# A change to a kernel

A Trainium2 kernel in raw Bass. Each change is traced through the code before it is run; then its result is given, and at the end why.

## The inputs

From the reference program:

~~~python
D_MODEL = 1024
BATCH = 1
SEQ = 512
DEPTH = 1
DEC_BATCH = 8
DEC_SEQ = 1
PAST_LEN = 4096
PAGE_SIZE = 128
ATT_GROUPS = ((128, 1), (512, 4), (2048, 16))
HEADS_PER_GROUP = 4
HEAD_DIM = 64
N_ATT_GROUPS = len(ATT_GROUPS)
N_ATT_HEADS = N_ATT_GROUPS * HEADS_PER_GROUP
ATT_OUT = HEADS_PER_GROUP * HEAD_DIM
QKV_GROUP = 3 * ATT_OUT
Q_BLOCK = 128
SSM_WIDTH = D_MODEL // 2
SSM_GROUP_CH = 16
SSM_GROUPS = SSM_WIDTH // SSM_GROUP_CH
SSM_STATE = 64
DT_MIN = 1e-3
DT_MAX = 1e-1
MEM_TOKENS = 256
MEM_HEADS = 4
MEM_HEAD_DIM = D_MODEL // 8
MEM_WIDTH = MEM_HEADS * MEM_HEAD_DIM
N_BRANCHES = 3
SSM_COL = N_ATT_GROUPS * QKV_GROUP
MEMQ_COL = SSM_COL + SSM_WIDTH
GATE_COL = MEMQ_COL + MEM_WIDTH
IN_COLS = GATE_COL + N_BRANCHES * D_MODEL
MOE_GROUPS = 4
EXPERTS_PER_GROUP = 8
N_EXPERTS = MOE_GROUPS * EXPERTS_PER_GROUP
TOP_K = 2
D_EXPERT = D_MODEL // 2
MOE_BLOCK = 128
RMS_EPS = 1e-6
kernel_name = 'hybrid_dilated_s5_hmoe_decode_step'
~~~

The reference program's inputs, by name, type and shape:

~~~text
x_prompt: float32 [1, 512, 1024]
x_sample: float32 [8, 1, 1024]
cache_swa0_k: float32 [1, 8, 128, 4, 64]
cache_swa0_v: float32 [1, 8, 128, 4, 64]
cache_swa1_k: float32 [1, 8, 512, 4, 64]
cache_swa1_v: float32 [1, 8, 512, 4, 64]
cache_swa2_k: float32 [1, 8, 2048, 4, 64]
cache_swa2_v: float32 [1, 8, 2048, 4, 64]
cache_mem_k: float32 [1, 8, 256, 4, 128]
cache_mem_v: float32 [1, 8, 256, 4, 128]
state_ssm_re: float32 [1, 8, 32, 64]
state_ssm_im: float32 [1, 8, 32, 64]
mem_prompt: float32 [1, 256, 1024]
norm1: float32 [1, 1024]
w_in: float32 [1, 1024, 6400]
lam_re: float32 [1, 32, 64]
lam_im: float32 [1, 32, 64]
log_dt: float32 [1, 32]
ssm_b_re: float32 [1, 32, 64, 16]
ssm_b_im: float32 [1, 32, 64, 16]
ssm_c_re: float32 [1, 32, 16, 64]
ssm_c_im: float32 [1, 32, 16, 64]
ssm_d: float32 [1, 512]
w_glu: float32 [1, 512, 512]
b_glu: float32 [1, 512]
w_att_out: float32 [1, 256, 1024]
w_ssm_out: float32 [1, 512, 1024]
w_mem_out: float32 [1, 512, 1024]
w_o: float32 [1, 1024, 1024]
norm_mem: float32 [1, 1024]
w_mk: float32 [1, 1024, 512]
w_mv: float32 [1, 1024, 512]
norm2: float32 [1, 1024]
w_grp: float32 [1, 1024, 4]
b_grp: float32 [1, 4]
w_exp: float32 [1, 1024, 32]
b_exp: float32 [1, 32]
w1: float32 [1, 32, 1024, 512]
w3: float32 [1, 32, 1024, 512]
w2: float32 [1, 32, 512, 1024]
norm_f: float32 [1024]
~~~

## The kernel

This version passes the check below. Parts that the changes do not touch are left out, as marked.

~~~python
from contextlib import ExitStack
import concourse.bass as bass
import numpy as np
from concourse import mybir
F32 = mybir.dt.float32
U32 = mybir.dt.uint32
I32 = mybir.dt.int32
ALU = mybir.AluOpType
ACT = mybir.ActivationFunctionType
AX = mybir.AxisListType.X
P = 128
D = 1024
KT = D // P
SEQ, NB = 512, 8
TOK = SEQ + NB
HALF = TOK // 2
NCLS = 4
WINDOWS = (128, 512, 2048)
DILS = (1, 4, 16)
NG, NH, DH = 3, 4, 64
ATT = NH * DH
SSMW, SG, SCH, SST = 512, 32, 16, 64
NJ = SG * SST // P
CH = 8
NCH = SEQ // CH
YC = NCH + NB
XC = YC + NB
LEVELS = 6
MEM, MH, MD = 256, 4, 128
NE, NGRP, EPG, FE = 32, 4, 8, 512
FT = FE // P
CAP = 64
MAXP = -(-TOK // CAP)
NT = 5
ROWS = (P, P, P, P, NB)
EPS = 1e-6
BIG = 1e30
ATT_SCALE = DH ** -0.5
MEM_SCALE = MD ** -0.5
TWO_PI = 2 * np.pi
ROUND = 1.5 * 2.0 ** 23
PI_A = 6.28125
PI_B = float(np.float32(np.floor((TWO_PI - PI_A) * 2 ** 22) / 2 ** 22))
PI_C = float(np.float32(TWO_PI - PI_A - PI_B))
T_QKV, T_MQ = 4, 22
N_PROJ, N_MEMT, N_GATE = 26, 8, 24
N_FIRST = N_PROJ + N_MEMT
KB = 256
XN = 13
PROJ = 30
RING = 83
S5 = 91
MK = 187
TOTAL_KB = 207
WBUF = (S5 + 48, S5)
CONSTS = (("ident", P), ("triu", P), ("ones", P), ("smask", CH), ("esel", NB), ("rev4", NGRP),
          ("rev32", NE), ("yrow", NE), ("slot", CAP), ("tokid", NT), ("valid", NT),
          ("passes", MAXP), ("decbias", NG * P), ("eps", 1))
NCONST = sum(n for _, n in CONSTS)
def slope(h):
    return float(2.0 ** (-8.0 * (h + 1) / (NG * NH)))
def wait_from(eng, s, n):
    if n > 0:
        eng.wait_ge(s, n)
def build(nc, t):
    with ExitStack() as ctx:
        arena = ctx.enter_context(nc.sbuf_tensor("arena", [P, TOTAL_KB * KB], F32))
        bank = ctx.enter_context(nc.psum_tensor("bank", [P, 8, 512], F32))
        gather_rows = ctx.enter_context(nc.sbuf_tensor("gather_rows", [CAP, NE], U32))
        gather_cur = ctx.enter_context(nc.sbuf_tensor("gather_cur", [CAP, 2], U32))
        y_rows = ctx.enter_context(nc.sbuf_tensor("y_rows", [P, 2, NT], U32))
        n_pass = ctx.enter_context(nc.sbuf_tensor("n_pass", [1, 1], I32))
        def sem(name):
            return ctx.enter_context(nc.semaphore(name))
        def view(lo, dims):
            n = int(np.prod(dims))
            assert lo + n <= TOTAL_KB * KB, (lo, dims)
            v = arena[:, lo:lo + n]
            if len(dims) > 1:
                names = "abcd"[:len(dims)]
                v = v.rearrange(f"p ({' '.join(names)}) -> p {' '.join(names)}",
                                **dict(zip(names, dims)))
            return v
        def at(kb, *dims):
            return view(int(round(kb * KB)), dims)
        top = [0]
        def keep(*dims):
            v = view(top[0], dims)
            top[0] += int(np.prod(dims))
            assert top[0] <= XN * KB
            return v
# ... lines 92 to 100 left out
        dec_cols = keep(N_PROJ, NB)
# ... lines 102 to 110 left out
        xn = at(XN, KT, TOK)
        proj = at(PROJ, N_PROJ, TOK)
        ring = [at(RING, KT, P), at(RING + 4, KT, P)]
# ... lines 114 to 137 left out
        memn = at(MK, KT, MEM)
        mkv = at(MK + 8, 2 * MH, MEM)
        mk_rows = at(MK + 12, 2, MH * MD)
        mv_rows = at(MK + 16, 2, MH * MD)
        gates = at(S5, N_GATE, TOK)
# ... lines 143 to 178 left out
        def rt(*dims):
            v = view((PROJ + 40) * KB + rtop[0], dims)
            rtop[0] += int(np.prod(dims))
            assert rtop[0] <= 12 * KB
            return v
# ... lines 184 to 189 left out
        chosen, count, over = rt(NT, NE), rt(NE), rt(MAXP)
# ... lines 191 to 204 left out
        yk = [[at(PROJ + 20 + 8 * b + 4 * k, D) for k in range(2)] for b in range(2)]
        fin = [at(PROJ + 52 + 4 * b, D) for b in range(2)]
        names = ("cst", "ssmp", "x", "mem", "win0", "win1", "small", "wglu", "dist0", "kdec0", "kdec1",
                 "vdec0", "vdec1", "wout", "wo", "xr", "gain2", "gainf", "dt", "lrdt", "trig", "sq", "ss",
                 "rms", "xn", "mn", "tile", "evac", "vchain", "achain", "cplx", "job", "jobfree", "toep",
                 "ucomb", "sprev", "states", "yadd", "z", "ssm", "krows", "kout", "krest", "out", "S", "T", "nmax",
                 "exp", "pn", "PT", "ptc", "O", "oc", "gevac", "mS", "mnmax", "mexp", "mpn", "mPT", "mptc",
                 "mO", "moc", "dprod", "dkdone", "dcopy", "drow", "dnmax", "dexp", "dpd", "dback", "dbackc",
                 "dvdone", "doc", "Pj", "Pfree", "merged", "wo_mm", "h", "hss", "hrms", "hn", "hnout", "ht",
                 "hnT", "lg", "gmax", "gexp", "chosen", "rank", "rtab", "npass", "hot", "idxmm", "idx", "xg0",
                 "xg1", "cur", "xt", "xc", "gu", "sg", "hid", "ht2", "hT", "y", "yc", "yo0", "yo1", "w13_0", "w13_1", "w2_0",
                 "w2_1", "yk0", "yk1", "fsum", "fadd", "yrow", "fss", "frms", "fin", "fout0", "fout1")
        s = {n: sem("s_" + n) for n in names + ("held",)}
        block = ctx.enter_context(nc.Block())
        class Jobs:
            def __init__(self):
                self.n = 0
            def take_pe(self, pe):
                wait_from(pe, s["jobfree"], self.n - 3)
                self.n += 1
                return bank[:, 4 + (self.n - 1) % 4, :]
            def take_act(self, act):
                act.wait_ge(s["job"], self.n + 1)
                self.n += 1
                return bank[:, 4 + (self.n - 1) % 4, :]
        J_ST = NJ * 2 // 4
        J_K = SG // 4
        J_UC = 4 * CH // 4
        J_U = -(-SG // 6)
        J_X = 2 * 3
        J_Y = SG // 4
        J_YT = 4 * 2
        J_GLU = 4 * 2
        E_ST = J_ST
        E_K = E_ST + J_K
        E_UC = E_K + J_UC
        E_U = E_UC + J_U
        E_X = E_U + J_X
        E_Y = E_X + J_Y
        E_YT = E_Y + J_YT
        E_GLU = E_YT + J_GLU
        J_KV = NG * 2 * NCLS
        E_KV = E_GLU + J_KV
        E_KVD = E_KV + NG
        E_MEM = E_KVD + 4
        KV = [(g, kv, r) for g in range(NG) for kv in (0, 1) for r in range(NCLS)]
        @block.sync
        def _(sp):
            def load_expert(u, e, n):
                w13, w2 = wb[u]
                sp.wait_ge(s["gu"], n * 2 + 2)
                for i, name in enumerate(("w1", "w3")):
                    sp.dma_start(w13[:, i], t[name][bass.ds(e, 1)].rearrange(
                        "o (p k) f -> p (o k) f", p=P)).then_inc(s[f"w13_{u}"], 16)
                sp.wait_ge(s["y"], n * 2 + 2)
                sp.dma_start(w2, t["w2"][bass.ds(e, 1)].rearrange(
                    "o (q p j) d -> p (o q) j d", q=2, p=P)).then_inc(s[f"w2_{u}"], 16)
            sp.dma_start(ssm_in, t["ssm_in"]).then_inc(s["ssmp"], 16)
            sp.dma_start(xn, t["xT"]).then_inc(s["x"], 16)
            sp.dma_start(cst, t["consts"]).then_inc(s["cst"], 16)
            with sp.Fori(0, (N_FIRST + N_GATE) // 2) as i2:
                for u in range(2):
                    sp.wait_ge(s["tile"], i2 * 2 + (u + 1))
                    sp.dma_start(ring[u], t["w_stream"][bass.ds(i2 * 2 + u, 1)].rearrange(
                        "o p k c -> (o p) k c")).then_inc(s[f"win{u}"], 16)
            sp.wait_ge(s["moc"], 4 * MH)
            for b in range(2):
# ... lines 272 to 323 left out
                else:
                    sp.dma_start(t["y_sample"], fin[T % 2][0:NB, :]).then_inc(s[f"fout{T % 2}"], 16)
            sp.wait_ge(s["fout0"], 3 * 16)
            sp.wait_ge(s["fout1"], 2 * 16)
        @block.gpsimd
        def _(pool):
            for dst, name in ((b_in, "b_in"), (c_in, "c_in"), (h0, "h0")):
                pool.dma_start(dst, t[name]).then_inc(s["small"], 16)
            pool.dma_start(memn, t["memT"]).then_inc(s["mem"], 16)
            for dst, name in ((gain1, "gain1"), (gain_mem, "gain_mem"), (ssm_d, "ssm_d"), (b_glu, "b_glu"),
                              (dist12, "dist12"), (w_route, "w_route")):
                pool.dma_start(dst, t[name]).then_inc(s["small"], 16)
            pool.dma_start(b_route, t["b_route"].partition_broadcast(P)).then_inc(s["small"], 16)
            pool.wait_ge(s["tile"], 2 + 2)
            with pool.Fori(0, NB) as b:
                for g in range(NG):
                    n = (WINDOWS[g] - 1) * ATT
                    for kv in "kv":
                        src = t[f"cache_swa{g}_{kv}"][bass.ds(b, 1)].rearrange("o m c -> o (m c)")
                        dst = t[f"sample_swa{g}_{kv}"][bass.ds(b, 1)].rearrange("o m c -> o (m c)")
                        pool.dma_start(dst[:, 0:n].rearrange("o (q x) -> (o q) x", q=16),
                                       src[:, ATT:ATT + n].rearrange("o (q x) -> (o q) x", q=16)
                                       ).then_inc(s["out"], 16)
            pool.wait_ge(s["job"], E_K)
            pool.memset(ucomb, 0.0).then_inc(s["ucomb"], 1)
            pool.wait_ge(s["evac"], N_PROJ + 2)
            pool.wait_ge(s["ucomb"], 1)
            for k in range(CH):
                lo = (k % NCLS) * P + k // NCLS
                pool.tensor_copy(ucomb[:, :, k, 0:NCH], proj[:, 0:4, lo:lo + P - 1:2]).then_inc(s["ucomb"], 1)
            pool.tensor_copy(ucomb[:, :, 0, NCH:YC], proj[:, 0:4, SEQ:TOK]).then_inc(s["ucomb"], 1)
            pool.tensor_copy(ucomb[:, :, CH - 1, YC:XC], proj[:, 0:4, SEQ:TOK]).then_inc(s["ucomb"], 1)
            pool.wait_ge(s["tile"], 2 + N_FIRST)
            pool.dma_start(w_glu, t["w_glu"]).then_inc(s["wglu"], 16)
            pool.wait_ge(s["states"], 3)
# ... lines 359 to 362 left out
            for g in range(NG):
                for kv, name in ((0, "k"), (1, "v")):
                    pool.wait_ge(s["krows"], 2 * g + kv + 1)
                    src = k_rows[g % 2] if kv == 0 else v_rows[:, g]
                    keep_rows = min(WINDOWS[g], SEQ)
                    a0 = (SEQ - keep_rows) // NCLS
                    pool.dma_start(t[f"prompt_swa{g}_{name}"].rearrange("(a r) c -> a r c", r=NCLS),
                                   src[a0:P]).then_inc(s["kout"], 16)
            pool.wait_ge(s["krows"], 2 * NG + 1)
            for g in range(NG):
                for kv, name in ((0, "k"), (1, "v")):
                    pool.dma_start(t[f"sample_swa{g}_{name}"][:, WINDOWS[g] - 1, :], kv_dec[0:NB, g, kv, :]
                                   ).then_inc(s["krest"], 16)
            pool.wait_ge(s["krows"], 2 * NG + 2)
            pool.dma_start(t["prompt_mem_v"].rearrange("(k p) c -> p k c", p=P), mv_rows).then_inc(s["krest"], 16)
            pool.wait_ge(s["krows"], 2 * NG + 3)
            pool.dma_start(t["prompt_mem_k"].rearrange("(k p) c -> p k c", p=P), mk_rows).then_inc(s["krest"], 16)
            pool.wait_ge(s["hnout"], 16 * NT)
            pool.wait_ge(s["npass"], 1)
            n_p = pool.value_load(n_pass[0:1, 0:1], min_val=1, max_val=MAXP)
            with pool.Fori(0, n_p) as p:
                pool.wait_ge(s["idx"], p + 1)
                pool.sem_inc(s["held"], 1)
                with pool.Fori(0, NE // 2) as e2:
# ... lines 387 to 391 left out
                        pool.sem_inc(s["held"], 1)
# ... lines 393 to 401 left out
                    pool.sem_inc(s["held"], 1)
# ... lines 403 to 411 left out
        def _(pe):
# ... lines 413 to 423 left out
            last.then_inc(s["ss"], 1)
            for k in range(KT):
                pe.wait_ge(s["sq"], KT + k + 1)
                last = pe.matmul(bank[:, 6, 0:MEM], ones, sqm[:, k, :], start=k == 0, stop=k == KT - 1)
            last.then_inc(s["ss"], 1)
            pe.wait_ge(s["xn"], KT)
            with pe.Fori(0, N_PROJ // 2) as i2:
                for u in range(2):
                    pe.wait_ge(s[f"win{u}"], i2 * 16 + 16)
                    pe.wait_ge(s["evac"], i2 * 2 + (u + 1))
                    for k in range(KT):
                        for h in range(2):
                            last = pe.matmul(bank[:, 2 * u + h, 0:HALF], ring[u][:, k, :],
                                             xn[:, k, h * HALF:(h + 1) * HALF],
                                             start=k == 0, stop=k == KT - 1)
                    last.then_inc(s["tile"], 1)
            pe.wait_ge(s["mn"], KT)
            with pe.Fori(0, N_MEMT // 2) as i2:
                for u in range(2):
                    pe.wait_ge(s[f"win{u}"], i2 * 16 + 16 * (N_PROJ // 2 + 1))
                    pe.wait_ge(s["evac"], i2 * 2 + (N_PROJ + u + 1))
                    for k in range(KT):
                        last = pe.matmul(bank[:, 2 * u, 0:MEM], ring[u][:, k, :], memn[:, k, :],
                                         start=k == 0, stop=k == KT - 1)
                    last.then_inc(s["tile"], 1)
            jobs = Jobs()
            pe.wait_ge(s["cplx"], 1)
            for ri in range(2):
                for j4 in range(NJ // 4):
                    b = jobs.take_pe(pe)
                    for q in range(4):
# ... lines 455 to 485 left out
                    for j in range(j0, min(j0 + 6, NJ)):
                        for o in (0, 64):
                            last = pe.matmul(b[o:o + 64, (j - j0) * XC:(j - j0 + 1) * XC],
                                             state_in[:, ri, j, o:o + 64], uch[:, 2 * j + o // 64, :],
                                             start=True, stop=True, skip_group_check=True)
                    last.then_inc(s["job"], 1)
            pe.wait_ge(s["toep"], CH)
            pe.wait_ge(s["sprev"], 3)
            for j4 in range(NJ // 4):
                for odd in range(2):
                    b = jobs.take_pe(pe)
                    o = 64 * odd
                    for q in range(4):
# ... lines 499 to 539 left out
            def gate_tile(i):
                wait_from(pe, s["gevac"], i)
                n = N_FIRST + i
                pe.wait_ge(s[f"win{n % 2}"], 16 * (n // 2 + 1))
                for k in range(KT):
                    for h in range(2):
                        last = pe.matmul(bank[:, h, 0:HALF], ring[n % 2][:, k, :],
                                         xn[:, k, h * HALF:(h + 1) * HALF], start=k == 0, stop=k == KT - 1)
                last.then_inc(s["tile"], 1)
            def scores(it):
                r, h = divmod(it, NH)
                o, q = 64 * (h % 2), h // 2
                wait_from(pe, s["T"], it)
                for g in range(NG):
                    keys = proj[o:o + 64, T_QKV + 6 * g + 2 + q, 0:SEQ] if g == 0 else \
                        proj[o:o + 64, T_QKV + 6 * g + 2 + q, r * P:(r + 1) * P]
                    out = bank[:, 2, :] if g == 0 else bank[:, 3, (g - 1) * P:g * P]
                    last = pe.matmul(out, proj[o:o + 64, T_QKV + 6 * g + q, r * P:(r + 1) * P], keys,
                                     start=True, stop=True)
                last.then_inc(s["S"], 1)
            pe.wait_ge(s["jobfree"], E_MEM)
            pe.wait_ge(s["evac"], 2 + N_FIRST)
            scores(0)
            for it in range(NCLS * NH):
                r, h = divmod(it, NH)
                gate_tile(it)
                pe.wait_ge(s["pn"], it + 1)
                wait_from(pe, s["ptc"], it)
                for q in range(6):
                    last = pe.transpose(bank[:, 4 + q // 4, q % 4 * P:(q % 4 + 1) * P], pr[:, q * P:(q + 1) * P],
                                        ident)
                last.then_inc(s["PT"], 1)
                if it + 1 < NCLS * NH:
                    scores(it + 1)
                pe.wait_ge(s["ptc"], it + 1)
                wait_from(pe, s["oc"], it)
                o = 64 * (h % 2)
                for q in range(6):
# ... lines 578 to 581 left out
            def mem_scores(it):
                r, h = divmod(it, MH)
                wait_from(pe, s["mexp"], it - 1)
                pe.matmul(bank[:, 2 + it % 2, 0:MEM], proj[:, T_MQ + h, r * P:(r + 1) * P], mkv[:, h, :],
                          start=True, stop=True).then_inc(s["mS"], 1)
            pe.wait_ge(s["ptc"], NCLS * NH)
            pe.wait_ge(s["oc"], NCLS * NH)
            pe.wait_ge(s["T"], NCLS * NH)
# ... lines 590 to 727 left out
                pe.sem_inc(s["held"], 1)
# ... lines 729 to 735 left out
                        pe.sem_inc(s["held"], 1)
# ... lines 737 to 768 left out
        def _(act):
            act.sem_inc(s["evac"], 2)
# ... lines 771 to 773 left out
            act.wait_ge(s["ssmp"], 16)
            act.activation(par[:, 0], ssm_in[:, 2], ACT.Exp).then_inc(s["dt"], 1)
            act.wait_ge(s["lrdt"], 1)
            act.activation(par[:, 2], par[:, 1], ACT.Exp).then_inc(s["dt"], 1)
            act.wait_ge(s["lrdt"], 2)
            act.activation(par[:, 5], par[:, 4], ACT.Sin).then_inc(s["trig"], 1)
            act.activation(par[:, 6], par[:, 4], ACT.Sin, scale=0.5).then_inc(s["trig"], 1)
            act.wait_ge(s["cst"], 16)
            act.wait_ge(s["ss"], 1)
            for h in range(2):
                act.activation(rms[:, h * HALF:(h + 1) * HALF], bank[:, h, 0:HALF], ACT.Sqrt, bias=eps_ap,
                               scale=1.0 / D).then_inc(s["rms"], 1)
            act.wait_ge(s["ss"], 2)
            act.activation(rmsm, bank[:, 6, 0:MEM], ACT.Sqrt, bias=eps_ap, scale=1.0 / D).then_inc(s["rms"], 1)
            with act.Fori(0, N_PROJ // 2) as i2:
                for u in range(2):
                    act.wait_ge(s["tile"], i2 * 2 + (u + 3))
                    dst = proj[:, bass.ds(i2 * 2 + u, 1), :].rearrange("p o (h t) -> p (o h) t", h=2)
                    act.activation(dst, bank[:, 2 * u:2 * u + 2, 0:HALF], ACT.Copy).then_inc(s["evac"], 1)
            with act.Fori(0, N_MEMT // 2) as i2:
                for u in range(2):
                    act.wait_ge(s["tile"], i2 * 2 + (N_PROJ + u + 3))
                    act.activation(mkv[:, bass.ds(i2 * 2 + u, 1), :].rearrange("p o t -> p (o t)"),
                                   bank[:, 2 * u, 0:MEM], ACT.Copy).then_inc(s["evac"], 1)
            jobs = Jobs()
            for ri in range(2):
                for j4 in range(NJ // 4):
                    b = jobs.take_act(act)
                    act.activation(state_in[:, ri, j4 * 4:j4 * 4 + 4, :].rearrange("p a b -> p (a b)"), b, ACT.Copy
                                   ).then_inc(s["jobfree"], 1)
# ... lines 804 to 822 left out
            for ri in range(2):
                for j0 in range(0, NJ, 6):
                    b = jobs.take_act(act)
                    n = min(6, NJ - j0)
                    act.activation(xst[:, ri, j0:j0 + n, :].rearrange("p a b -> p (a b)"), b[:, 0:n * XC], ACT.Copy
                                   ).then_inc(s["jobfree"], 1)
            act.wait_ge(s["sprev"], 3)
            for j4 in range(NJ // 4):
                for odd in range(2):
                    b = jobs.take_act(act)
                    for q in range(4):
                        g = 2 * (j4 * 4 + q) + odd
                        last = act.activation(ytok[0:YC, :, g * SCH:(g + 1) * SCH],
# ... lines 836 to 858 left out
            for g, kv, r in KV:
# ... lines 860 to 862 left out
                dst = k_rows[g % 2][:, r, :] if kv == 0 else v_rows[:, g, r, :]
                act.activation(dst, b[:, 0:ATT], ACT.Copy).then_inc(s["jobfree"], 1)
                if r == NCLS - 1:
                    act.wait_ge(s["jobfree"], jobs.n)
# ... lines 867 to 873 left out
            for kv in (1, 0):
                for m in range(2):
                    b = jobs.take_act(act)
                    act.activation((mv_rows if kv else mk_rows)[:, m, :], b, ACT.Copy).then_inc(s["jobfree"], 1)
                act.wait_ge(s["jobfree"], jobs.n)
                act.sem_inc(s["krows"], 1)
            def gate_out(i):
                act.wait_ge(s["tile"], 2 + N_FIRST + i + 1)
                act.activation(gates[:, i, :].rearrange("p (h t) -> p h t", h=2), bank[:, 0:2, 0:HALF], ACT.Exp,
                               scale=-1.0).then_inc(s["gevac"], 1)
            act.wait_ge(s["kout"], 16 * (2 * NG))
            for it in range(NCLS * NH):
                act.wait_ge(s["nmax"], it + 1)
                wait_from(act, s["PT"], it)
                act.activation(pr, sc, ACT.Exp, bias=stat[:, 2 * (it % 2) + 1:2 * (it % 2) + 2], scale=ATT_SCALE,
                               accum_out=stat[:, 8 + it % 2:9 + it % 2]).then_inc(s["exp"], 1)
                gate_out(it)
                act.wait_ge(s["PT"], it + 1)
                wait_from(act, s["O"], it)
                act.activation(prT[:, 0:512], bank[:, 4, :], ACT.Copy)
                act.activation(prT[:, 512:768], bank[:, 5, 0:256], ACT.Copy).then_inc(s["ptc"], 1)
            for it in range(NCLS * MH):
                act.wait_ge(s["mnmax"], it + 1)
                wait_from(act, s["mPT"], it - 1)
                if it == 0:
                    act.wait_ge(s["PT"], NCLS * NH)
                act.activation(pm[it % 2], bank[:, 2 + it % 2, 0:MEM], ACT.Exp,
                               bias=stat[:, 16 + it % 2:17 + it % 2], scale=MEM_SCALE,
                               accum_out=stat[:, 18 + it % 2:19 + it % 2]).then_inc(s["mexp"], 1)
                if it % 2 == 0:
                    gate_out(NCLS * NH + it // 2)
                act.wait_ge(s["mPT"], it + 1)
                wait_from(act, s["mO"], it - 1)
                act.activation(pmT[it % 2], bank[:, 4 + it % 2, 0:MEM], ACT.Copy).then_inc(s["mptc"], 1)
            act.wait_ge(s["dnmax"], 2)
            act.activation(dsc[0:64].rearrange("p a b -> p (a b)"), dsc[0:64].rearrange("p a b -> p (a b)"),
                           ACT.Exp, bias=stat[0:64, 25:26], scale=ATT_SCALE, accum_out=stat[0:64, 26:27]
                           ).then_inc(s["dexp"], 1)
            act.activation(dm[0:32, :], bank[0:32, 5, 0:MEM], ACT.Exp, bias=stat[0:32, 29:30], scale=MEM_SCALE,
                           accum_out=stat[0:32, 30:31]).then_inc(s["dexp"], 1)
            act.wait_ge(s["dback"], 1)
            act.activation(dpT.rearrange("p a b -> p (a b)"), bank[:, 4, 0:NG * 64], ACT.Copy).then_inc(s["dbackc"], 1)
            act.activation(dmT.rearrange("p a b -> p (a b)"), bank[:, 5, 0:64], ACT.Copy).then_inc(s["dbackc"], 1)
            act.activation(dpn[0:NB].rearrange("p a b -> p (a b)"), bank[0:NB, 7, 0:NG * 64], ACT.Copy
                           ).then_inc(s["dbackc"], 1)
# ... lines 919 to 924 left out
            for T in range(NT):
                n = ROWS[T]
                act.activation(stat[0:n, 37 + T:38 + T], stat[0:n, 32 + T:33 + T], ACT.Sqrt, bias=eps_ap[0:n],
                               scale=1.0 / D).then_inc(s["hrms"], 1)
            for T in range(NT):
                n = ROWS[T]
# ... lines 931 to 936 left out
                act.activation(hnT[T % 2][:, 4:8, 0:n],
                               bank[:, 2 * (T % 2) + 1, :].rearrange("p (k a) -> p k a", k=4)[:, :, 0:n],
                               ACT.Copy).then_inc(s["hnT"], 1)
            act.wait_ge(s["gmax"], 1)
            act.activation(ex4.rearrange("p a b -> p (a b)"), ex4.rearrange("p a b -> p (a b)"), ACT.Exp
                           ).then_inc(s["gexp"], 1)
            act.wait_ge(s["gmax"], 2)
            act.activation(r5[5], r5[4], ACT.Exp).then_inc(s["gexp"], 1)
            act.wait_ge(s["npass"], 1)
            act.wait_ge(s["lg"], NT)
            n_p = act.value_load(n_pass[0:1, 0:1], min_val=1, max_val=MAXP)
            with act.Fori(0, n_p) as p:
                with act.Fori(0, NE // 2) as e2:
                    for u in range(2):
# ... lines 951 to 955 left out
                        act.wait_ge(s[f"yo{u}"], (p * (NE // 2) + e2) * 16 + 16)
                        act.activation(y_sb[u], bank[:, 6 + u, :], ACT.Copy).then_inc(s["yc"], 1)
                        act.wait_ge(s["yc"], step + (u + 3))
                        act.wait_ge(s["fsum"], p * NT + NT)
                        act.dma_start(t["y_slots"][bass.ds(e2 * 2 + u, 1)].rearrange(
                            "a c (q d) -> (a q) c d", q=2), y_sb[u]).then_inc(s[f"yo{u}"], 16)
            for T in range(NT):
# ... lines 963 to 969 left out
                act.activation(stat[0:n, 47 + T:48 + T], stat[0:n, 42 + T:43 + T], ACT.Sqrt, bias=eps_ap[0:n],
                               scale=1.0 / D).then_inc(s["frms"], 1)
        @block.vector
        def _(dve):
            TT, TS, STT = dve.tensor_tensor, dve.tensor_scalar, dve.scalar_tensor_tensor
            chain = [0]
            def then(*ins):
                for i in ins:
                    i.then_inc(s["vchain"], 1)
                chain[0] += len(ins)
                dve.wait_ge(s["vchain"], chain[0])
# ... lines 981 to 996 left out
            lim = float(np.float32(3.1415925))
            TS(red, red, lim, -lim, ALU.min, ALU.max).then_inc(s["lrdt"], 1)
            dve.wait_ge(s["x"], 16)
            for k in range(KT):
                TT(sq[:, k, :], xn[:, k, :], xn[:, k, :], ALU.mult).then_inc(s["sq"], 1)
            dve.wait_ge(s["mem"], 16)
            for k in range(KT):
                TT(sqm[:, k, :], memn[:, k, :], memn[:, k, :], ALU.mult).then_inc(s["sq"], 1)
            dve.wait_ge(s["small"], 160)
            dve.wait_ge(s["rms"], 2)
            then(dve.reciprocal(rms, rms))
            for k in range(KT):
                STT(out=xn[:, k, :], in0=xn[:, k, :], scalar=gain1[:, k:k + 1], in1=rms, op0=ALU.mult,
                    op1=ALU.mult).then_inc(s["xn"], 1)
            dve.wait_ge(s["rms"], 3)
            then(dve.reciprocal(rmsm, rmsm))
            for k in range(KT):
                STT(out=memn[:, k, :], in0=memn[:, k, :], scalar=gain_mem[:, k:k + 1], in1=rmsm, op0=ALU.mult,
                    op1=ALU.mult).then_inc(s["mn"], 1)
            ar, ai, cosm = par[:, 8], par[:, 9], par[:, 10]
            t1, t2, den, nr, zr, zi = (par[:, i] for i in range(11, 17))
# ... lines 1018 to 1027 left out
            then(TT(zi, zi, den, ALU.mult))
            def cmul(out, a, b, shape, tmp=None, neg_im=False):
                n = int(np.prod(shape))
                names = "abcd"[:len(shape)]
                flat = f"p ({' '.join(names)}) -> p {' '.join(names)}"
                u, v = (x[:, 0:n] for x in (tmp or ctmp))
                if len(shape) > 1:
                    u, v = (x.rearrange(flat, **dict(zip(names, shape))) for x in (u, v))
                then(TT(u, a[1], b[1], ALU.mult), TT(out[0], a[0], b[0], ALU.mult),
                     TT(v, a[0], b[1], ALU.mult), TT(out[1], a[1], b[0], ALU.mult))
                if neg_im:
                    then(TT(out[0], out[0], u, ALU.subtract),
                         STT(out=out[1], in0=out[1], scalar=-1.0, in1=v, op0=ALU.mult, op1=ALU.subtract))
                else:
                    then(TT(out[0], out[0], u, ALU.subtract), TT(out[1], out[1], v, ALU.add))
            def ri(x, *idx):
                return [x[(slice(None), i) + idx] for i in range(2)]
            def wide(x, axis, shape):
                return x.unsqueeze(axis).to_broadcast([P] + list(shape))
# ... lines 1047 to 1060 left out
            cmul(ri(ba), [wide(x, 3, full) for x in ri(rpw)], [wide(x, 2, full) for x in ri(bbar)], full)
            dve.sem_inc(s["cplx"], 1)
            then(*[dve.tensor_copy(x, wide(y, 2, full)) for x, y in zip(ri(brep), ri(bbar))])
            full = (NJ, CH + 1, SCH)
            cmul(ri(cw), [wide(x, 3, full) for x in ri(pw)], [wide(x, 2, full) for x in ri(c_in)], full, neg_im=True)
            dve.sem_inc(s["cplx"], 1)
            dve.wait_ge(s["evac"], 2 + N_PROJ)
            dve.tensor_copy(dec_cols, proj[:, :, SEQ:TOK]).then_inc(s["dprod"], 1)
            dve.wait_ge(s["jobfree"], E_K)
            dve.wait_ge(s["cst"], 16)
            for k in range(CH):
                w = (CH - k) * SCH
                sm = c["smask"][:, k:k + 1]
                if k == 0:
                    TS(toep, kern, sm, None, ALU.mult).then_inc(s["toep"], 1)
                else:
                    dve.wait_ge(s["toep"], k)
# ... lines 1078 to 1095 left out
            dve.tensor_copy(sprev[:, :, :, NCH:YC], h0).then_inc(s["sprev"], 1)
            for i in range(2):
                last = dve.tensor_copy(sprev[:, i, :, 1:NCH], xst[:, i, :, 0:NCH - 1])
            last.then_inc(s["sprev"], 1)
            for i in range(2):
                dve.tensor_copy(st_prompt[:, i, :], xst[:, i, :, NCH - 1]).then_inc(s["states"], 1)
            for ct in range(4):
                dve.wait_ge(s["jobfree"], E_Y + 2 * (ct + 1))
                STT(out=ycol[:, ct, :], in0=proj[:, ct, :], scalar=ssm_d[:, ct:ct + 1], in1=ycol[:, ct, :],
                    op0=ALU.mult, op1=ALU.add).then_inc(s["yadd"], 1)
            for ct in range(4):
                dve.wait_ge(s["jobfree"], E_YT + 2 * (ct + 1))
                TT(ssmT[:, ct, :], zcol[:, ct, :], glu[:, ct, :], ALU.mult).then_inc(s["ssm"], 1)
            dve.wait_ge(s["kout"], 16 * (2 * NG))
            dve.wait_ge(s["dist0"], 16)
            def o_copy(it):
                r, h = divmod(it, NH)
                o = 64 * (h % 2)
                dve.wait_ge(s["O"], it + 1)
                dve.tensor_copy(attT[o:o + 64, h // 2, r * P:(r + 1) * P], bank[o:o + 64, 6, 0:P]
                                ).then_inc(s["oc"], 1)
            for it in range(NCLS * NH):
                r, h = divmod(it, NH)
                mx, nm, dn, rd = (stat[:, i:i + 1] for i in (2 * (it % 2), 2 * (it % 2) + 1, 8 + it % 2, 10 + it % 2))
                dve.wait_ge(s["S"], it + 1)
                wait_from(dve, s["exp"], it)
                sl = -slope(h) / ATT_SCALE
                STT(out=sc[:, 0:512], in0=dist0[:, r, :], scalar=sl, in1=bank[:, 2, :], op0=ALU.mult,
# ... lines 1124 to 1129 left out
                then(dve.tensor_reduce(mx, sc, AX, ALU.max))
                TS(nm, mx, -ATT_SCALE, None, ALU.mult).then_inc(s["nmax"], 1)
                if it:
                    o_copy(it - 1)
                dve.wait_ge(s["exp"], it + 1)
                then(dve.reciprocal(rd, dn))
                TS(pr, pr, rd, None, ALU.mult).then_inc(s["pn"], 1)
            o_copy(NCLS * NH - 1)
            def mo_copy(it):
                r, h = divmod(it, MH)
                dve.wait_ge(s["mO"], it + 1)
                dve.tensor_copy(memT[:, h, r * P:(r + 1) * P], bank[:, 6 + it % 2, 0:P]).then_inc(s["moc"], 1)
            for it in range(NCLS * MH):
                b = it % 2
                mx, nm, dn, rd = (stat[:, i:i + 1] for i in (20 + b, 16 + b, 18 + b, 22 + b))
                dve.wait_ge(s["mS"], it + 1)
                then(dve.tensor_reduce(mx, bank[:, 2 + b, 0:MEM], AX, ALU.max))
                wait_from(dve, s["mexp"], it - 1)
                TS(nm, mx, -MEM_SCALE, None, ALU.mult).then_inc(s["mnmax"], 1)
                if it:
                    mo_copy(it - 1)
                dve.wait_ge(s["mexp"], it + 1)
                then(dve.reciprocal(rd, dn))
                TS(pm[b], pm[b], rd, None, ALU.mult).then_inc(s["mpn"], 1)
            mo_copy(NCLS * MH - 1)
            dve.wait_ge(s["dprod"], 1)
            six = dec_cols[:, T_QKV:T_MQ, :].rearrange("p (g x) b -> p g x b", g=NG)
            TT(newprod, six[:, :, 0:2, :], six[:, :, 2:4, :], ALU.mult).then_inc(s["dprod"], 1)
            then(dve.memset(ds_k, 0.0), dve.memset(zero, 0.0), dve.memset(dsc, 0.0))
            dve.wait_ge(s["dkdone"], NB)
# ... lines 1160 to 1171 left out
            then(dve.tensor_reduce(stat[0:64, 24:25], dsc[0:64].rearrange("p a b -> p (a b)"), AX, ALU.max),
                 dve.tensor_reduce(stat[0:32, 28:29], bank[0:32, 5, 0:MEM], AX, ALU.max))
            TS(stat[0:64, 25:26], stat[0:64, 24:25], -ATT_SCALE, None, ALU.mult).then_inc(s["dnmax"], 1)
            TS(stat[0:32, 29:30], stat[0:32, 28:29], -MEM_SCALE, None, ALU.mult).then_inc(s["dnmax"], 1)
            dve.wait_ge(s["dexp"], 2)
            then(dve.reciprocal(stat[0:64, 27:28], stat[0:64, 26:27]),
                 dve.reciprocal(stat[0:32, 31:32], stat[0:32, 30:31]))
            then(TS(dsc[0:64].rearrange("p a b -> p (a b)"), dsc[0:64].rearrange("p a b -> p (a b)"),
                    stat[0:64, 27:28], None, ALU.mult))
            TS(dm[0:32, :], dm[0:32, :], stat[0:32, 31:32], None, ALU.mult).then_inc(s["dpd"], 1)
            for g in range(NG):
                TS(dpd[0:64, g, :], ident[0:64, 0:64], dsc[0:64, g, P:P + 1], None, ALU.mult).then_inc(s["dpd"], 1)
            dve.wait_ge(s["dvdone"], NB)
            dve.tensor_copy(attT[:, :, SEQ:TOK], bank[:, 6, 0:16].rearrange("p (q b) -> p q b", q=2)
                            ).then_inc(s["doc"], 1)
            dve.tensor_copy(memT[:, :, SEQ:TOK], bank[:, 7, 256:256 + MH * NB].rearrange("p (h b) -> p h b", h=MH)
                            ).then_inc(s["doc"], 1)
            for j in range(KT):
                for i in range(3):
                    g = gates[:, 3 * j + i, :]
                    then(TS(g, g, 1.0, None, ALU.add))
                    then(dve.reciprocal(g, g))
                    dve.wait_ge(s["Pj"], 3 * j + i + 1)
                    TT(g.rearrange("p (h t) -> p h t", h=2), g.rearrange("p (h t) -> p h t", h=2),
                       bank[:, 2 * i:2 * i + 2, 0:HALF], ALU.mult).then_inc(s["Pfree"], 1)
                    dve.wait_ge(s["Pfree"], 3 * j + i + 1)
                then(TT(gates[:, 3 * j, :], gates[:, 3 * j, :], gates[:, 3 * j + 1, :], ALU.add))
                TT(gates[:, 3 * j, :], gates[:, 3 * j, :], gates[:, 3 * j + 2, :], ALU.add).then_inc(s["merged"], 1)
            dve.wait_ge(s["xr"], 16 * NT)
            for T in range(NT):
# ... lines 1202 to 1222 left out
            def over5(x, n):
                return x.unsqueeze(1).to_broadcast([P, NT, n])
            def first_max(out, x, mx, key, rev, n, kbest):
                then(dve.tensor_reduce(mx, x, AX, ALU.max))
                then(TT(key, x, wide(mx, 2, (NT, n)), ALU.is_equal))
                then(TT(key, key, over5(rev, n), ALU.mult))
                then(dve.tensor_reduce(kbest, key, AX, ALU.max))
                then(TT(out, over5(rev, n), wide(kbest, 2, (NT, n)), ALU.is_equal))
# ... lines 1231 to 1266 left out
            with dve.Fori(0, n_p) as p:
# ... lines 1268 to 1276 left out
                for k in range(2):
                    TT(row_now[k], row_now[k], inpass[k], ALU.mult).then_inc(s["rtab"], 1)
                    TT(gate_now[k], gatek[k], inpass[k], ALU.mult).then_inc(s["rtab"], 1)
                    TS(slotk[k], slotk[k], -float(CAP), None, ALU.add).then_inc(s["rtab"], 1)
                dve.wait_ge(s["rtab"], p * 12 + 12)
                for k in range(2):
# ... lines 1283 to 1314 left out
def shape_constants():
# ... lines 1316 to 1326 left out
    c["rev4"] = np.tile(NGRP - np.arange(NGRP), (P, 1))
    c["rev32"] = np.tile(NE - np.arange(NE), (P, 1))
    c["yrow"] = np.tile(np.arange(NE) * CAP, (P, 1))
    c["slot"] = np.tile(np.arange(CAP), (P, 1))
    c["tokid"] = i[:, None] + P * np.arange(NT)[None, :]
    c["valid"] = c["tokid"] < TOK
    c["passes"] = np.tile(CAP * np.arange(MAXP), (P, 1))
# ... lines 1334 to 1353 left out
def kernel(**inputs):
# ... lines 1355 to 1358 left out
    def feat(w):
        return w.reshape(-1, P, w.shape[-1]).transpose(1, 0, 2)
    def states(x):
        lead = x.shape[:-2]
        y = x.reshape(lead + (NJ, P))
        return np.moveaxis(y, -1, 0)
# ... lines 1365 to 1392 left out
        for kv in "kv":
# ... lines 1394 to 1402 left out
        for kv in "kv":
# ... lines 1404 to 1407 left out
    for name, x in a.items():
        x = np.ascontiguousarray(x)
        arrays["in_" + name] = x
        t[name] = nc.dram_tensor("in_" + name, x.shape, F32, kind="ExternalInput").ap()
    for name, shape in outs.items():
        t[name] = nc.dram_tensor("out_" + name, shape, F32, kind="ExternalOutput").ap()
    t["hn_dram"] = nc.dram_tensor("hn_dram", (TOK, D), F32).ap()
    t["y_dram"] = nc.dram_tensor("y_dram", (NE * CAP, D), F32).ap()
# ... lines 1416 to 1419 left out
    def swa(kind, g, kv):
        x = o[f"{kind}_swa{g}_{kv}"]
        return x.reshape(1, 1 if kind == "prompt" else NB, -1, NH, DH)
    def st_p(i):
        return np.ascontiguousarray(o["st_prompt"][:, i].T).reshape(1, 1, SG, SST)
    def st_d(i):
        return np.ascontiguousarray(o["st_dec"][:, i].transpose(2, 1, 0)).reshape(1, NB, SG, SST)
# ... lines 1427 to 1433 left out
~~~

## The check

Each version is built for the chip and then run in the instruction-level simulator with its race detector on. The run must end, and the outputs must be finite and agree with the reference within bounds. A version can fail by a data race, a semaphore race, a deadlock, NaN or inf, wrong values, a read of memory that it has not written, or a refusal by the build. The simulator fills memory that was never written with NaN and refuses most reads of bytes that still belong to an earlier tile.

## Change 1, to the kernel above

~~~diff
--- before.py
+++ after.py
@@ -208,7 +208,7 @@
                  "vdec0", "vdec1", "wout", "wo", "xr", "gain2", "gainf", "dt", "lrdt", "trig", "sq", "ss",
                  "rms", "xn", "mn", "tile", "evac", "vchain", "achain", "cplx", "job", "jobfree", "toep",
                  "ucomb", "sprev", "states", "yadd", "z", "ssm", "krows", "kout", "krest", "out", "S", "T", "nmax",
-                 "exp", "pn", "PT", "ptc", "O", "oc", "gevac", "mS", "mnmax", "mexp", "mpn", "mPT", "mptc",
+                 "exp", "pn", "PT", "ptc", "O", "oc", "gevac", "gsig", "mS", "mnmax", "mexp", "mpn", "mPT", "mptc",
                  "mO", "moc", "dprod", "dkdone", "dcopy", "drow", "dnmax", "dexp", "dpd", "dback", "dbackc",
                  "dvdone", "doc", "Pj", "Pfree", "merged", "wo_mm", "h", "hss", "hrms", "hn", "hnout", "ht",
                  "hnT", "lg", "gmax", "gexp", "chosen", "rank", "rtab", "npass", "hot", "idxmm", "idx", "xg0",
@@ -327,6 +327,18 @@
             sp.wait_ge(s["fout1"], 2 * 16)
         @block.gpsimd
         def _(pool):
+            def shift_caches(b0, b1, first):
+                with pool.Fori(0, b1 - b0) as i:
+                    for part, (groups, kv) in enumerate((((2,), "k"), ((0, 1), "k"), ((2,), "v"), ((0, 1), "v"))):
+                        pool.wait_ge(s["tile"], i * 4 + (2 + first + part))
+                        pool.sem_inc(s["held"], 1)
+                        for g in groups:
+                            n = (WINDOWS[g] - 1) * ATT
+                            src = t[f"cache_swa{g}_{kv}"][bass.ds(i + b0, 1)].rearrange("o m c -> o (m c)")
+                            dst = t[f"sample_swa{g}_{kv}"][bass.ds(i + b0, 1)].rearrange("o m c -> o (m c)")
+                            pool.dma_start(dst[:, 0:n].rearrange("o (q x) -> (o q) x", q=16),
+                                           src[:, ATT:ATT + n].rearrange("o (q x) -> (o q) x", q=16)
+                                           ).then_inc(s["out"], 16)
             for dst, name in ((b_in, "b_in"), (c_in, "c_in"), (h0, "h0")):
                 pool.dma_start(dst, t[name]).then_inc(s["small"], 16)
             pool.dma_start(memn, t["memT"]).then_inc(s["mem"], 16)
@@ -334,19 +346,10 @@
                               (dist12, "dist12"), (w_route, "w_route")):
                 pool.dma_start(dst, t[name]).then_inc(s["small"], 16)
             pool.dma_start(b_route, t["b_route"].partition_broadcast(P)).then_inc(s["small"], 16)
-            pool.wait_ge(s["tile"], 2 + 2)
-            with pool.Fori(0, NB) as b:
-                for g in range(NG):
-                    n = (WINDOWS[g] - 1) * ATT
-                    for kv in "kv":
-                        src = t[f"cache_swa{g}_{kv}"][bass.ds(b, 1)].rearrange("o m c -> o (m c)")
-                        dst = t[f"sample_swa{g}_{kv}"][bass.ds(b, 1)].rearrange("o m c -> o (m c)")
-                        pool.dma_start(dst[:, 0:n].rearrange("o (q x) -> (o q) x", q=16),
-                                       src[:, ATT:ATT + n].rearrange("o (q x) -> (o q) x", q=16)
-                                       ).then_inc(s["out"], 16)
+            shift_caches(0, 5, 4)
             pool.wait_ge(s["job"], E_K)
             pool.memset(ucomb, 0.0).then_inc(s["ucomb"], 1)
-            pool.wait_ge(s["evac"], N_PROJ + 2)
+            pool.wait_ge(s["evac"], 4 + 2)
             pool.wait_ge(s["ucomb"], 1)
             for k in range(CH):
                 lo = (k % NCLS) * P + k // NCLS
@@ -377,6 +380,7 @@
             pool.dma_start(t["prompt_mem_v"].rearrange("(k p) c -> p k c", p=P), mv_rows).then_inc(s["krest"], 16)
             pool.wait_ge(s["krows"], 2 * NG + 3)
             pool.dma_start(t["prompt_mem_k"].rearrange("(k p) c -> p k c", p=P), mk_rows).then_inc(s["krest"], 16)
+            shift_caches(5, NB, N_FIRST + 1)
             pool.wait_ge(s["hnout"], 16 * NT)
             pool.wait_ge(s["npass"], 1)
             n_p = pool.value_load(n_pass[0:1, 0:1], min_val=1, max_val=MAXP)
@@ -427,25 +431,18 @@
                 last = pe.matmul(bank[:, 6, 0:MEM], ones, sqm[:, k, :], start=k == 0, stop=k == KT - 1)
             last.then_inc(s["ss"], 1)
             pe.wait_ge(s["xn"], KT)
-            with pe.Fori(0, N_PROJ // 2) as i2:
-                for u in range(2):
-                    pe.wait_ge(s[f"win{u}"], i2 * 16 + 16)
-                    pe.wait_ge(s["evac"], i2 * 2 + (u + 1))
-                    for k in range(KT):
-                        for h in range(2):
-                            last = pe.matmul(bank[:, 2 * u + h, 0:HALF], ring[u][:, k, :],
-                                             xn[:, k, h * HALF:(h + 1) * HALF],
-                                             start=k == 0, stop=k == KT - 1)
-                    last.then_inc(s["tile"], 1)
-            pe.wait_ge(s["mn"], KT)
-            with pe.Fori(0, N_MEMT // 2) as i2:
-                for u in range(2):
-                    pe.wait_ge(s[f"win{u}"], i2 * 16 + 16 * (N_PROJ // 2 + 1))
-                    pe.wait_ge(s["evac"], i2 * 2 + (N_PROJ + u + 1))
-                    for k in range(KT):
-                        last = pe.matmul(bank[:, 2 * u, 0:MEM], ring[u][:, k, :], memn[:, k, :],
-                                         start=k == 0, stop=k == KT - 1)
-                    last.then_inc(s["tile"], 1)
+            def x_tiles(first, count):
+                with pe.Fori(0, count // 2) as i2:
+                    for u in range(2):
+                        pe.wait_ge(s[f"win{u}"], i2 * 16 + (8 * first + 16))
+                        pe.wait_ge(s["evac"], i2 * 2 + (first + u + 1))
+                        for k in range(KT):
+                            for h in range(2):
+                                last = pe.matmul(bank[:, 2 * u + h, 0:HALF], ring[u][:, k, :],
+                                                 xn[:, k, h * HALF:(h + 1) * HALF],
+                                                 start=k == 0, stop=k == KT - 1)
+                        last.then_inc(s["tile"], 1)
+            x_tiles(0, T_MQ)
             jobs = Jobs()
             pe.wait_ge(s["cplx"], 1)
             for ri in range(2):
@@ -489,6 +486,16 @@
                                              state_in[:, ri, j, o:o + 64], uch[:, 2 * j + o // 64, :],
                                              start=True, stop=True, skip_group_check=True)
                     last.then_inc(s["job"], 1)
+            x_tiles(T_MQ, N_PROJ - T_MQ)
+            pe.wait_ge(s["mn"], KT)
+            with pe.Fori(0, N_MEMT // 2) as i2:
+                for u in range(2):
+                    pe.wait_ge(s[f"win{u}"], i2 * 16 + 16 * (N_PROJ // 2 + 1))
+                    pe.wait_ge(s["evac"], i2 * 2 + (N_PROJ + u + 1))
+                    for k in range(KT):
+                        last = pe.matmul(bank[:, 2 * u, 0:MEM], ring[u][:, k, :], memn[:, k, :],
+                                         start=k == 0, stop=k == KT - 1)
+                    last.then_inc(s["tile"], 1)
             pe.wait_ge(s["toep"], CH)
             pe.wait_ge(s["sprev"], 3)
             for j4 in range(NJ // 4):
@@ -785,16 +792,13 @@
                                scale=1.0 / D).then_inc(s["rms"], 1)
             act.wait_ge(s["ss"], 2)
             act.activation(rmsm, bank[:, 6, 0:MEM], ACT.Sqrt, bias=eps_ap, scale=1.0 / D).then_inc(s["rms"], 1)
-            with act.Fori(0, N_PROJ // 2) as i2:
-                for u in range(2):
-                    act.wait_ge(s["tile"], i2 * 2 + (u + 3))
-                    dst = proj[:, bass.ds(i2 * 2 + u, 1), :].rearrange("p o (h t) -> p (o h) t", h=2)
-                    act.activation(dst, bank[:, 2 * u:2 * u + 2, 0:HALF], ACT.Copy).then_inc(s["evac"], 1)
-            with act.Fori(0, N_MEMT // 2) as i2:
-                for u in range(2):
-                    act.wait_ge(s["tile"], i2 * 2 + (N_PROJ + u + 3))
-                    act.activation(mkv[:, bass.ds(i2 * 2 + u, 1), :].rearrange("p o t -> p (o t)"),
-                                   bank[:, 2 * u, 0:MEM], ACT.Copy).then_inc(s["evac"], 1)
+            def x_tiles(first, count):
+                with act.Fori(0, count // 2) as i2:
+                    for u in range(2):
+                        act.wait_ge(s["tile"], i2 * 2 + (first + u + 3))
+                        dst = proj[:, bass.ds(i2 * 2 + (first + u), 1), :].rearrange("p o (h t) -> p (o h) t", h=2)
+                        act.activation(dst, bank[:, 2 * u:2 * u + 2, 0:HALF], ACT.Copy).then_inc(s["evac"], 1)
+            x_tiles(0, T_MQ)
             jobs = Jobs()
             for ri in range(2):
                 for j4 in range(NJ // 4):
@@ -826,6 +830,12 @@
                     n = min(6, NJ - j0)
                     act.activation(xst[:, ri, j0:j0 + n, :].rearrange("p a b -> p (a b)"), b[:, 0:n * XC], ACT.Copy
                                    ).then_inc(s["jobfree"], 1)
+            x_tiles(T_MQ, N_PROJ - T_MQ)
+            with act.Fori(0, N_MEMT // 2) as i2:
+                for u in range(2):
+                    act.wait_ge(s["tile"], i2 * 2 + (N_PROJ + u + 3))
+                    act.activation(mkv[:, bass.ds(i2 * 2 + u, 1), :].rearrange("p o t -> p (o t)"),
+                                   bank[:, 2 * u, 0:MEM], ACT.Copy).then_inc(s["evac"], 1)
             act.wait_ge(s["sprev"], 3)
             for j4 in range(NJ // 4):
                 for odd in range(2):
@@ -879,8 +889,8 @@
                 act.sem_inc(s["krows"], 1)
             def gate_out(i):
                 act.wait_ge(s["tile"], 2 + N_FIRST + i + 1)
-                act.activation(gates[:, i, :].rearrange("p (h t) -> p h t", h=2), bank[:, 0:2, 0:HALF], ACT.Exp,
-                               scale=-1.0).then_inc(s["gevac"], 1)
+                act.activation(gates[:, i, :].rearrange("p (h t) -> p h t", h=2), bank[:, 0:2, 0:HALF], ACT.Copy
+                               ).then_inc(s["gevac"], 1)
             act.wait_ge(s["kout"], 16 * (2 * NG))
             for it in range(NCLS * NH):
                 act.wait_ge(s["nmax"], it + 1)
@@ -905,6 +915,9 @@
                 act.wait_ge(s["mPT"], it + 1)
                 wait_from(act, s["mO"], it - 1)
                 act.activation(pmT[it % 2], bank[:, 4 + it % 2, 0:MEM], ACT.Copy).then_inc(s["mptc"], 1)
+            act.wait_ge(s["gevac"], N_GATE)
+            act.activation(gates.rearrange("p a b -> p (a b)"), gates.rearrange("p a b -> p (a b)"), ACT.Sigmoid
+                           ).then_inc(s["gsig"], 1)
             act.wait_ge(s["dnmax"], 2)
             act.activation(dsc[0:64].rearrange("p a b -> p (a b)"), dsc[0:64].rearrange("p a b -> p (a b)"),
                            ACT.Exp, bias=stat[0:64, 25:26], scale=ATT_SCALE, accum_out=stat[0:64, 26:27]
@@ -1064,8 +1077,6 @@
             full = (NJ, CH + 1, SCH)
             cmul(ri(cw), [wide(x, 3, full) for x in ri(pw)], [wide(x, 2, full) for x in ri(c_in)], full, neg_im=True)
             dve.sem_inc(s["cplx"], 1)
-            dve.wait_ge(s["evac"], 2 + N_PROJ)
-            dve.tensor_copy(dec_cols, proj[:, :, SEQ:TOK]).then_inc(s["dprod"], 1)
             dve.wait_ge(s["jobfree"], E_K)
             dve.wait_ge(s["cst"], 16)
             for k in range(CH):
@@ -1099,6 +1110,8 @@
             last.then_inc(s["sprev"], 1)
             for i in range(2):
                 dve.tensor_copy(st_prompt[:, i, :], xst[:, i, :, NCH - 1]).then_inc(s["states"], 1)
+            dve.wait_ge(s["evac"], 2 + N_PROJ)
+            dve.tensor_copy(dec_cols, proj[:, :, SEQ:TOK]).then_inc(s["dprod"], 1)
             for ct in range(4):
                 dve.wait_ge(s["jobfree"], E_Y + 2 * (ct + 1))
                 STT(out=ycol[:, ct, :], in0=proj[:, ct, :], scalar=ssm_d[:, ct:ct + 1], in1=ycol[:, ct, :],
@@ -1186,11 +1199,10 @@
                             ).then_inc(s["doc"], 1)
             dve.tensor_copy(memT[:, :, SEQ:TOK], bank[:, 7, 256:256 + MH * NB].rearrange("p (h b) -> p h b", h=MH)
                             ).then_inc(s["doc"], 1)
+            dve.wait_ge(s["gsig"], 1)
             for j in range(KT):
                 for i in range(3):
                     g = gates[:, 3 * j + i, :]
-                    then(TS(g, g, 1.0, None, ALU.add))
-                    then(dve.reciprocal(g, g))
                     dve.wait_ge(s["Pj"], 3 * j + i + 1)
                     TT(g.rearrange("p (h t) -> p h t", h=2), g.rearrange("p (h t) -> p h t", h=2),
                        bank[:, 2 * i:2 * i + 2, 0:HALF], ALU.mult).then_inc(s["Pfree"], 1)
~~~

### Trace

1. The diff in order.
   - `names` gains `"gsig"`.
   - Pool: the cache shift loop becomes `shift_caches(b0, b1, first)`, which waits on `tile` before each part and increments `held` and `out`. It is called as `shift_caches(0, 5, 4)` before the `ucomb` work and as `shift_caches(5, NB, N_FIRST + 1)` after the `krest` DMAs.
   - Pool: the `evac` wait before the `ucomb` copies drops from N_PROJ + 2 to 4 + 2.
   - PE: the projection loop becomes `x_tiles(first, count)`, run for tiles 0..21 before the jobs and 22..25 after the X jobs. The memory tiles move there too (banks 0 and 2, `win`, `evac`, `tile`).
   - ACT: the same split. `gate_out` becomes Copy, and one Sigmoid over `gates` increments `gsig`.
   - DVE: the `dec_cols` copy moves after `st_prompt`. The add and reciprocal on the gates go, and a `gsig` wait comes in.

2. `gsig`: ACT increments it once after `act.wait_ge(s["gevac"], N_GATE)`, and DVE waits for 1. `gate_out` runs 16 times in the attention loop and 8 times in the memory loop, 24 in all, equal to N_GATE. Sigmoid(x) equals 1/(1+exp(-x)), so the removed DVE steps are replaced. The operand is SBUF fp32 with 24*520 = 12480 elements, below the 64K limit for the free dimension. This place closes.

3. The base value of `tile`. ACT evacuates tile 0 after `tile` >= 0 + (0 + 0 + 3) = 3, and `gate_out(i)` waits for 2 + N_FIRST + i + 1. SP waits for 1 and 2 before the very first two loads. So `tile` starts from 2, as `act.sem_inc(s["evac"], 2)` does for `evac`, and after n finished tiles it reads n + 2. The increment itself lies in PE lines left out, but the printed waits fix the count.

4. `x_tiles` on PE. For first=0, tile 0 waits `win0` >= 16 and `evac` >= 1. Tile 10 (i2=5, u=0) waits `win0` >= 96 and `evac` >= 11, so 9 evacuations (tiles 0..8), and bank pair 0/1 was last used by tile 8. Tile 21 (i2=10, u=1) waits `win1` >= 176 and `evac` >= 22, so 20 evacuations through tile 19. For first=22, tile 22 waits `win0` >= 8*22+16 = 192 = 16*12, its twelfth load, and `evac` >= 23. Tile 25 waits `win1` >= 208 and `evac` >= 26. Memory tile 26 waits `win0` >= 16*14 = 224, correct for its fourteenth load. The banks and ring slots are sound.

5. Do the jobs meet these banks? Jobs use banks 4..7, the tiles 0..3. Bank 6 is read by ACT for `rmsm`. Job 2 writes bank 6, but PE has already passed `evac` >= 3 for tile 2, and ACT made that increment after the `rmsm` activation. Closed by program order on ACT and the `evac` wait.

6. Pool trips of `shift_caches(0, 5, 4)`. The wait is `pool.wait_ge(s["tile"], i * 4 + (2 + first + part))` with first=4 and part 0..3.
   - i=0: 6, 7, 8, 9.
   - i=1: 10, 11, 12, 13.
   - i=2: 14, 15, 16, 17.
   - i=3: 18, 19, 20, 21.
   - i=4: 22, 23, 24, 25.
   The last wait asks for 25, which is 23 finished tiles.

7. Who supplies the 23rd tile? PE runs `x_tiles(0, T_MQ)` with T_MQ = 22, leaving `tile` = 24. The next `tile` increment is in `x_tiles(T_MQ, N_PROJ - T_MQ)`, placed after the ST, K, UC, U and X jobs. Could another engine raise `tile`? In the printed code only PE does, once per tile, and the counts in SP, ACT and `gate_out` leave no room for an extra one.

8. Can PE reach that second call while Pool sits at 25? The UC jobs, J_UC = 4*CH//4 = 8, read `ucomb`, and the U jobs after them turn their result into the `uch` operand which the X matmuls read. `ucomb` is written only by Pool: `pool.memset(ucomb, 0.0)` and ten `tensor_copy` calls, all after `shift_caches(0, 5, 4)` in Pool's stream. The PE wait on `ucomb` is among the lines left out. The kernel passed with the race detector on, and Pool is the sole incrementer of `ucomb` and sole writer of that buffer, so the consumers must be ordered after those copies. In the old stream Pool waited only for `tile` >= 4 there, and all 34 tiles preceded the jobs.

9. Is there a way round through ACT? ACT performs `x_tiles(0, T_MQ)`, then `take_act` through the X jobs, which wait on `job` values that PE cannot produce without `ucomb`. DVE's `sprev` needs `xst` from those X jobs. SP loads tiles 22 and 23 (waits of 23 and 24), then stops at 25 for tile 24. Nothing advances: Pool needs tile 22, PE needs `ucomb`, `ucomb` needs Pool. The cycle does not depend on timing.

10. The remaining places, briefly. The second call has waits starting at 2 + 35 = 37 and ending at 8 + 37 + 3 = 48, below the final 60, and PE's gate tiles do not need Pool beyond `krows`/`kout`, issued earlier. The rows i + b0 cover 0..4 and 5..7, all eight. The new `evac` >= 6 means tiles 0..3 are evacuated, the very tiles `proj[:, 0:4]` that the copies read. `dec_cols` still waits for all 26 tiles and is placed after the X-dependent DVE work. ACT evacuates tiles 22..25 without waiting on later DVE work, so no second cycle forms there.

11. Weighing: the only fault found is the last wait of the first Pool call, 25 against a maximum of 24. It holds on every schedule and stops the run before any output is complete. The forecast is a deadlock between Pool and PE, resting on the ordering of `ucomb` before its PE readers.

Verdict before the run: it deadlocks (chance of passing: 4 in 100).

### Result

The version deadlocked.

~~~text
DeadlockException: Deadlock detected!
simulate(): machine quiescent with 29 timeline(s) still parked — deadlock:
  core 0 I-3248: parked on SemWait { wait: SyncWait { sync_type: semaphore, id: 131, ant_name: Some("s_job"), wait_mode: sem_ge_imm, wait_value: Some(17), wait_reg: None }, receive_overhead_ns: 8 }
  core 0 I-357: parked on SemWait { wait: SyncWait { sync_type: semaphore, id: 126, ant_name: Some("s_tile"), wait_mode: sem_ge_reg, wait_value: None, wait_reg: Some("Pool_tmp_354") }, receive_overhead_ns: 8 }
  core 0 I-4194: parked on SemWait { wait: SyncWait { sync_type: semaphore, id: 132, ant_name: Some("s_jobfree"), wait_mode: sem_ge_imm, wait_value: Some(36), wait_reg: None }, receive_overhead_ns: 7 }
[cut]
~~~

## Trying a fix

Steps 6 to 9 found it. `Pool_tmp_354` on `s_tile` is Pool short of 25 when `tile` stops at 24; `s_job` 17 is ACT's first UC job, `s_jobfree` 36 is E_X, likely DVE. The list is cut. Pool's last early wait must be at most T_MQ + 2.

~~~diff
--- before.py
+++ after.py
@@ -347,5 +347,5 @@
                 pool.dma_start(dst, t[name]).then_inc(s["small"], 16)
             pool.dma_start(b_route, t["b_route"].partition_broadcast(P)).then_inc(s["small"], 16)
-            shift_caches(0, 5, 4)
+            shift_caches(0, 5, 3)
             pool.wait_ge(s["job"], E_K)
             pool.memset(ucomb, 0.0).then_inc(s["ucomb"], 1)
~~~

With `first` = 3 the twenty waits run from 5 to 24, and PE brings `tile` to 24 in `x_tiles(0, T_MQ)` without Pool. Pool can then write `ucomb`, so the jobs and tiles 22 to 25 follow. The second call ends at 48, below 60, and the rows and `out` total stay the same. The remaining risk is a fault hidden until now, such as overlapping buffers in left-out lines that the later memory tiles meet. Chance of passing: 84 in 100.

The patched version passed the check.

The pass confirms that a last early wait of 24 is reachable and that the later tiles, the gates and the second shift call then complete in the simulator; the patched version was not run on a chip. The patch cures the fault by taking the unreachable count out of Pool's path. It gives up only a little pacing: each early cache part may start one tile sooner. That `s_jobfree` belongs to DVE remains a guess at left-out lines.

## Why change 1 failed

A wait may not need an increment that is issued only after something behind that same wait. The rule follows from the code, and the Trainium skill's page on debugging hangs lists unsatisfiable semaphore waits as a cause, so a chip would hang as well (not run). Before the change PE finished all 34 tiles ahead of the jobs, and Pool asked only for a `tile` count of 4 before it wrote `ucomb`.

The trace in hindsight. The forecast was right. Steps 6 and 7 decided it and hold. One phrase in step 10 is false: "do not need Pool beyond `krows`/`kout`". `krows` is raised by ACT with `act.sem_inc(s["krows"], 1)`; Pool only waits on it and supplies `kout`.

Step 8 rested on left-out PE lines for the `ucomb` wait, and step 3 inferred the base of 2. The message agrees with both, and a bound of 24 that passes where 25 hangs fixes the base. The pass of the patched version also fits step 10's finding of no second cycle.

To carry over. When a producer's loop is split around work that depends on another engine, recount the last trip of every wait on that producer's semaphore against the count reached before the split. Include the waits that merely pace DMAs on the engine feeding that work.
